# A change to a kernel

A Trainium2 kernel in raw Bass. Each change is traced through the code before it is run; then its result is given, and at the end why.

## The inputs

From the reference program:

~~~python
D_MODEL = 1024
BATCH = 1
SEQ = 256
DEPTH = 2
EPS = 1e-6
SB_HEADS = 8
SB_HEAD_DIM = D_MODEL // 16
SB_WIDTH = SB_HEADS * SB_HEAD_DIM
SB_BLOCK = 128
GLA_HEADS = 4
GLA_DV = D_MODEL // 8
GLA_DK = GLA_DV // 2
GLA_KW = GLA_HEADS * GLA_DK
GLA_VW = GLA_HEADS * GLA_DV
GLA_GATE_RANK = 16
GLA_GATE_NORM = 16.0
GLA_CHUNK = 64
AB_SPLITS = [SB_WIDTH, 2 * SB_WIDTH, 3 * SB_WIDTH,
             3 * SB_WIDTH + GLA_KW, 3 * SB_WIDTH + 2 * GLA_KW,
             3 * SB_WIDTH + 2 * GLA_KW + GLA_VW,
             3 * SB_WIDTH + 2 * GLA_KW + 2 * GLA_VW]
AB_IN = 3 * SB_WIDTH + 2 * GLA_KW + 2 * GLA_VW + GLA_GATE_RANK
AB_MIX = SB_WIDTH + GLA_VW
SGU_WIDTH = 2 * D_MODEL
SGU_GROUPS = 8
SGU_GROUP_DIM = SGU_WIDTH // SGU_GROUPS
SGU_CHUNK = 128
PEER_HEADS = 8
PEER_TOPK = 16
N_KEYS = 128
N_EXPERTS = N_KEYS * N_KEYS
PEER_QDIM = 256
PEER_QHALF = PEER_QDIM // 2
PEER_TOKEN_BLOCK = 128
kernel_name = "hybrid_sb_gla_sgu_peer"
_drawn_inputs = setup_inputs
def setup_inputs(seed: int = 0) -> dict:
    key = jax.random.key(seed)
    ks = jax.random.split(key, 20)
    n_even = (DEPTH + 1) // 2
    n_odd = DEPTH // 2
    nrm = jax.random.normal
    f32 = jnp.float32
    return {
        "x": nrm(ks[0], (BATCH, SEQ, D_MODEL), f32),
        "norm_mix": 1.0 + 0.02 * nrm(ks[1], (DEPTH, D_MODEL), f32),
        "norm_ffn": 1.0 + 0.02 * nrm(ks[2], (DEPTH, D_MODEL), f32),
        "ab_w_in": nrm(ks[3], (n_even, D_MODEL, AB_IN), f32) * D_MODEL ** -0.5,
        "ab_w_alpha2": nrm(ks[4], (n_even, GLA_GATE_RANK, GLA_KW), f32) * GLA_GATE_RANK ** -0.5,
        "ab_b_alpha2": 0.1 * nrm(ks[5], (n_even, GLA_KW), f32),
        "ab_gla_norm": 1.0 + 0.02 * nrm(ks[6], (n_even, GLA_VW), f32),
        "ab_w_out": nrm(ks[7], (n_even, AB_MIX, D_MODEL), f32) * AB_MIX ** -0.5,
        "c_w_in": nrm(ks[8], (n_odd, D_MODEL, 2 * SGU_WIDTH), f32) * D_MODEL ** -0.5,
        "c_v_norm": 1.0 + 0.02 * nrm(ks[9], (n_odd, SGU_WIDTH), f32),
        "c_w_spatial": nrm(ks[10], (n_odd, SGU_GROUPS, SGU_CHUNK, SGU_CHUNK), f32) * SGU_CHUNK ** -0.5,
        "c_b_spatial": 1.0 + 0.02 * nrm(ks[11], (n_odd, SGU_GROUPS, SGU_CHUNK), f32),
        "c_w_out": nrm(ks[12], (n_odd, SGU_WIDTH, D_MODEL), f32) * SGU_WIDTH ** -0.5,
        "peer_w_q": nrm(ks[13], (DEPTH, D_MODEL, PEER_HEADS * PEER_QDIM), f32) * D_MODEL ** -0.5,
        "peer_subkeys": nrm(ks[14], (DEPTH, PEER_HEADS, 2, N_KEYS, PEER_QHALF), f32) * PEER_QHALF ** -0.5,
        "peer_u": nrm(ks[15], (DEPTH, N_EXPERTS, D_MODEL), f32) * D_MODEL ** -0.5,
        "peer_v": nrm(ks[16], (DEPTH, N_EXPERTS, D_MODEL), f32) * PEER_HEADS ** -0.5,
        "final_norm": 1.0 + 0.02 * nrm(ks[17], (D_MODEL,), f32),
    }
def setup_inputs(seed=0):
    import zlib
    import numpy as np
    out = dict(_drawn_inputs(seed))
    spreads = {}
    factors = {}
    for name, (base, spread) in spreads.items():
        noise = np.random.default_rng([zlib.crc32(name.encode()), seed]).standard_normal(out[name].shape)
        drawn = base * np.exp(spread * noise) if base else spread * noise
        out[name] = __import__('jax').numpy.asarray(drawn.astype(out[name].dtype))
    for name, factor in factors.items():
        out[name] = (out[name] * factor).astype(out[name].dtype)
    return out
~~~

## The kernel

This version passes the check below. Parts that the changes do not touch are left out, as marked.

~~~python
import concourse.bass as bass
from concourse import mybir
from collections import namedtuple
from contextlib import ExitStack
P = 128
NBLK = 2
T = P * NBLK
D = 1024
KT = D // P
CH = 512
EPS = 1e-6
SBH, SBD = 8, 64
GH, GDK, GDV, GC = 4, 64, 128, 64
RANK = 16
GATE_NORM = 16.0
SGW, SGG, SGC = 2048, 8, 256
PH, TOPK, NK = 8, 16, 128
NE = PH * TOPK
NEG = -1.0e30
LOWEST = -3.0e38
SLOTS = 8
STEPS = NE
PARTS = 4
PHEADS = PH // PARTS
PQ = 2 * PHEADS
WB = 4
BATCHES = 6
N_CONSTS = 2
N_MASKS = 14
IDENT_MASKS = 2
MIX_COLS, GLA_COLS, ALPHA_COLS, BIAS_COLS = 0, 2 * KT, 2 * KT + GH, 2 * KT + GH + 2
GAIN_COLS = BIAS_COLS + SGG
VNORM_COLS = GAIN_COLS + 3 * KT
N_COLS = VNORM_COLS + SGW // P
LAST_COL = 11
VNORM_COL = 14
def banks_of(kind, args):
    return {"TRANSPOSE": lambda: 2 * len(args[0]), "PROJQK": lambda: 4, "PROJV": lambda: 1,
            "RANK": lambda: 1, "ALPHA": lambda: 1, "GQ": lambda: 1, "GK": lambda: 1, "GG": lambda: 1, "GV": lambda: 1,
            "KD": lambda: 2, "GS": lambda: NBLK, "KV": lambda: 2 if args[0] == 0 else 1, "SOUT": lambda: 1,
            "GLAREAD": lambda: 1, "GLAT": lambda: 1,
            "VEC": lambda: 2, "VVEC": lambda: 2,
            "QPROD": lambda: 1, "QDOT": lambda: 1,
            "ZPROJ": lambda: 1, "MIXG": lambda: 1, "MIXT": lambda: 1, "MIXO": lambda: 1,
            }.get(kind, lambda: 0)()
TAKES = {"HTAKE": "TRANSPOSE", "STAKE": "SOUT", "GLATAKE": "GLAT", "QTAKE": "QPROD", "DTAKE": "QDOT", "QMORE": "QPROD", "ZMORE": "ZPROJ", "OMORE": "MIXO",
         "ZTAKE": "ZPROJ", "GTAKE": "MIXG", "TTAKE": "MIXT", "OTAKE": "MIXO"}
PIECES_OF = {"QMORE": 4, "ZMORE": 2, "OMORE": 2}
def first_chunk_holds(layer, m):
    return layer == 0 and m == 0
def chunks_of(kind, args):
    if kind == "QPROD":
        layer, b, m, heads = args
        return int(layer == 1 or (b == 0 and not first_chunk_holds(layer, m)))
    if kind in ("GG", "GV"):
        return int(kind == "GG" and args[0] == 0)
    return {"PROJQK": 2, "GQ": 1, "WOUT": 2, "ZPROJ": 1, "MIXO": 2}.get(kind, 0)
def in_batch(i):
    if i < 2:
        return [(hd, 0, 0) for hd in range(4 * i, 4 * i + 4)]
    return [(hd, kb, 1) for hd in (2 * i - 4, 2 * i - 3) for kb in range(NBLK)]
STICK_BANK = (0, 1, 2, 3, 0, 1)
GAINS = ("ffn0", "ffn1", "final")
ALL = tuple(range(PHEADS))
TILES = 2 * PHEADS
Z_PIECES = 4
O_PIECES = 8
Z_ORDER = ((4, 5, 6, 7, 0, 1, 2, 3), (3, 2, 4, 5, 6, 7, 0, 1))
LOW_ROOMS = ((0, 1), (2, 3))
SCORES_ROOM, Z_HIGH_ROOM, Z_LOW_ROOM = 4, 5, 6
MORE_ROOMS = (7, 8)
N_ROOMS = 9
TK_PARTS = 6
def gather_with(layer, b, *schedules):
    behind = {}
    for step, stage in (entry for schedule in schedules for entry in schedule):
        behind.setdefault(step, []).append(stage)
    out, at = [("ACC", layer, b)], 0
    for step in range(STEPS):
        if step in behind or step + 1 == STEPS:
            out.append(("GATHER", layer, b, at, step + 1))
            out += behind.get(step, [])
            at = step + 1
    return out
def transposed(norm, *blocks):
    return [("TRANSPOSE", blocks, norm), ("HTAKE", blocks, norm)]
def scored(layer, b, m, heads):
    q = (layer, b, m, heads)
    return [("QPROD", *q)] + [("QMORE", *q, i) for i in range(1, 2 * len(heads))] + [("QTAKE", *q), ("QDOT", *q)]
def projected(at, layer, b, m, gap=2):
    q = (layer, b, m, ALL)
    steps = [int(at + gap * i) for i in range(TILES)]
    done = steps[-1] + 1
    return ([(steps[0], ("QPROD", *q))] + [(steps[i], ("QMORE", *q, i)) for i in range(1, TILES)]
            + [(done, ("QTAKE", *q)), (done + 1, ("QDOT", *q)), (done + 3, ("DTAKE", *q))])
def ranked_now(layer, b, hd):
    out = [("TOPK", layer, b, hd, part) for part in range(TK_PARTS)]
    return out[:4] + [("GEXP", layer, b, hd)] + out[4:]
def ranked(at, layer, b, hd, gap=1):
    out = [(at + gap * part, ("TOPK", layer, b, hd, part)) for part in range(TK_PARTS)]
    return out[:4] + [(at + gap * 4, ("GEXP", layer, b, hd))] + out[4:]
def normed(at, name, b):
    vec = [(at + 1, ("VEC", name, b))] if name in GAINS else []
    return [(at, ("NORM", name, (b,)))] + vec + [(at + 1, ("NMEAN", name, b)), (at + 2, ("NSCALE", name, b))]
def normed_now(name, *blocks):
    return [("NORM", name, blocks)] + [(part, name, b) for b in blocks for part in ("NMEAN", "NSCALE")]
def mixed(at, b, k):
    return [(at, ("MIXG", b, k)), (at + 2, ("GTAKE", b, k)), (at + 3, ("MIXT", b, k)), (at + 5, ("TTAKE", b, k))]
def trunk_for(b, gap, order, between={}):
    out = [(0, ("QKEYS", 1))] if b == 0 else []
    out += [(1, ("ADD", 0, b))] + normed(2, "mix1", b) + [(5, ("TRANSPOSE", (b,), "mix1")), (6, ("HTAKE", (b,), "mix1"))]
    at = 7
    for j in order:
        steps = [int(at + gap * q) for q in range(Z_PIECES)]
        out += [(steps[0], ("ZPROJ", b, j))] + [(steps[q], ("ZMORE", b, j, q)) for q in range(1, Z_PIECES)]
        end = steps[-1]
        at += gap * Z_PIECES
        out += [(end + 1, ("ZTAKE", b, j))]
        if j == 7:
            out += [(end + 2, ("VNORM", b)), (int(at), ("VVEC", b, 0)), (end + 4, ("VMEAN", b)), (end + 5, ("VSCALE", b, 0))]
        elif j < 4:
            if j == 0:
                out += [(int(at), ("VVEC", b, 1)), (int(at) + 1, ("VSCALE", b, 1))]
            if order[0] == 4:
                out += mixed(end, b, j)
            elif j == 0:
                for i, k in enumerate((2, 3, 0)):
                    out += mixed(int(at) + 2 + 2 * i, b, k)
            elif j == 1:
                out += mixed(end + 1, b, j)
        if j in between:
            out += projected(at, 1, *between[j], gap)
            at += gap * TILES
    for n in range(2):
        steps = [int(at + gap * q) for q in range(O_PIECES)]
        out += [(steps[0], ("MIXO", b, n))] + [(steps[q], ("OMORE", b, n, q)) for q in range(1, O_PIECES)]
        at += gap * O_PIECES
        out += [(steps[-1] + 2, ("OTAKE", b, n))]
    at = steps[-1] + 2
    out += normed(at + 1, "ffn1", b) + [(at + 4, ("TRANSPOSE", (b,), "ffn1")), (at + 5, ("HTAKE", (b,), "ffn1"))]
    return sorted(out + projected(at + 5, 1, b, 0, 1.5) + ranked(at + 14, 1, b, 0), key=lambda entry: entry[0])
def ranks_for(b):
    return (ranked(0, 1, b, 1) + projected(1, 1, b, 1, 1.5) + ranked(12, 1, b, 2, 2) + ranked(25, 1, b, 3, 2)
            + ranked(39, 1, b, 4, 2) + ranked(52, 1, b, 5, 2) + ranked(68, 1, b, 6, 2) + ranked(83, 1, b, 7, 2))
def parts_for(b):
    return ranks_for(b) + projected(25, 1, b, 2) + projected(53, 1, b, 3)
def parts_of_layer0():
    out = [(0, ("SOUT", 1)), (1, ("STAKE", 1)), (1, ("GLASTAT", 1)), (2, ("GLAMEAN", 1)), (3, ("GLAOUT", 1)),
           (4, ("GLAT", 1)), (5, ("GLATAKE", 1)), (6, ("SPATIAL",)), (20, ("CAUSAL",))]
    out += [(step, ("OUT", 1, n, q)) for n, steps in enumerate(((2, 3, 6, 7), (4, 5, 8, 9))) for q, step in enumerate(steps)]
    out += ranked(0, 0, 0, 1) + [(10, ("OADD", 1))] + normed(11, "ffn0", 1)
    out += [(15, ("TRANSPOSE", (1,), "ffn0")), (16, ("HTAKE", (1,), "ffn0"))]
    return (out + projected(12, 0, 0, 1, 1) + ranked(20, 0, 0, 2) + ranked(26, 0, 0, 3)
            + projected(27, 0, 0, 2) + ranked(38, 0, 0, 4, 2) + projected(38, 0, 1, 1, 5) + ranked(50, 0, 0, 5, 2)
            + projected(56, 0, 1, 2, 3) + projected(68, 0, 0, 3, 1.5) + ranked(77, 0, 0, 6) + projected(76, 0, 1, 0, 4)
            + ranked(85, 0, 0, 7, 2) + projected(91, 0, 1, 3, 4) + ranked(97, 0, 1, 0, 2) + ranked(108, 0, 1, 1, 2)
            + ranked(120, 0, 1, 2))
def rest_of_layer0():
    return (ranked(2, 0, 1, 3, 2) + ranked(14, 0, 1, 4, 2) + ranked(26, 0, 1, 5, 2) + ranked(37, 0, 1, 6, 2)
            + ranked(48, 0, 1, 7, 2))
PLAN = ([("COLS",)] + normed_now("mix0", 0) + normed_now("mix0", 1) + transposed("mix0", 0, 1)
        + [("PROJQK",), ("STICKZ", 0), ("STICKZ", 1), ("SOFT", 0), ("SOFTLN", 0), ("LOG", 0), ("SOFT", 1), ("SOFTLN", 1),
           ("LOG", 1), ("PROJV", 0), ("RANK",), ("STICKE", 0), ("ALPHA",), ("STICKE", 1), ("GQ",), ("GK",),
           ("GG", 0), ("KD",), ("GG", 1), ("GS",), ("GV", 0), ("QKEYS", 0), ("WOUT",), ("SOUT", 0), ("STAKE", 0), ("KV", 0),
           ("OUT", 0, 0, 0), ("OUT", 0, 0, 1), ("GLAREAD", 0), ("OUT", 0, 1, 0), ("OUT", 0, 1, 1),
           ("GLASTAT", 0), ("GLAMEAN", 0), ("GLAOUT", 0), ("GLAT", 0), ("GLATAKE", 0), ("OUT", 0, 0, 2), ("OUT", 0, 0, 3), ("OUT", 0, 1, 2), ("OUT", 0, 1, 3),
           ("VEC", "ffn0", 0), ("STICKZ", 2), ("STICKZ", 3), ("OADD", 0), *normed_now("ffn0", 0),
           ("TRANSPOSE", (0,), "ffn0"), ("HTAKE", (0,), "ffn0")]
        + scored(0, 0, 0, (0,)) + [("DTAKE", 0, 0, 0, (0,)), ("STICKZ", 4), ("STICKZ", 5), ("SOFT", 2, 3, 4, 5)]
        + ranked_now(0, 0, 0)
        + [("SOFTLN", 2, 3, 4, 5), ("GV", 1), ("PROJV", 1), ("LOG", 2, 3, 4, 5)] + scored(0, 0, 0, (1,))[:-1]
        + [("STICKE", 2), ("STICKE", 3), ("KV", 1), ("QDOT", 0, 0, 0, (1,)), ("DTAKE", 0, 0, 0, (1,)),
           ("STICKE", 4), ("STICKE", 5), ("GLAREAD", 1)]
        + gather_with(0, 0, parts_of_layer0())
        + gather_with(0, 1, trunk_for(0, 1.9, Z_ORDER[0]), rest_of_layer0())
        + gather_with(1, 0, ranks_for(0), trunk_for(1, 1.6, Z_ORDER[1], {4: (0, 2), 0: (0, 3)}))
        + gather_with(1, 1, [(1, ("ADD", 1, 0))], parts_for(1), normed(14, "final", 0) + [(16, ("STORE", 0))])
        + [("FINISH",)])
IDS_ORDER = {stage[1:]: k for k, stage in enumerate(s for s in PLAN if s[0] == "GEXP")}
Place = namedtuple("Place", "bank chunk x_writes banks")
def walk():
    bank = chunk = x_writes = 0
    banks, chunks = {}, {}
    for kind, *args in PLAN:
        first = (TAKES[kind], *args[:PIECES_OF.get(kind, len(args))]) if kind in TAKES else (kind, *args)
        banks[kind, *args] = banks[first] if kind in TAKES else bank
        if first == (kind, *args):
            shared = kind == "QPROD" and args[0] == 0 and args[1] == 1 and args[2] > 0
            chunks[first] = chunks["QPROD", 0, 0, *args[2:]] if shared else chunk
        yield kind, args, Place(banks[kind, *args], chunks.get(first, chunk), x_writes, banks)
        bank += banks_of(kind, args)
        chunk += chunks_of(kind, args)
        x_writes += kind in ("ADD", "OADD") or (kind == "OTAKE" and args[1] == 1)
def half_uses(kind, args, places):
    if kind == "ZPROJ":
        return (places["ZMORE", *args, 1], places["ZMORE", *args, 3])
    if kind == "MIXO":
        return tuple(places["OMORE", *args, q] for q in (1, 3, 5, 7))
    if kind == "QPROD":
        last = (0, 1, *args[2:]) if args[0] == 0 else args
        done = places["QMORE", *last, TILES - 1] if len(args[3]) == PHEADS else places["QTAKE", *args]
        return (done, done)
    return None
def weight_rooms():
    places = {stage: at for at, stage in enumerate(PLAN)}
    last_mix = [max(places["MIXT", b, k] for k in range(4)) for b in range(NBLK)]
    spans = {SCORES_ROOM: [(places["TOPK", 0, 1, PH - 1, TK_PARTS - 1], places["VEC", "final", 0])]}
# ... lines 208 to 217 left out
    for kind, args, at in walk():
        for i in range(chunks_of(kind, args)):
# ... lines 220 to 222 left out
            for half in range(2):
                if uses is None:
                    room, wait = 2 * (n % 2) + half, "used"
                    used_until[room] = places["OUT", 1, i, 3] if kind == "WOUT" else places[name]
                elif name in kept and half in kept_halves[kept[name]]:
                    room, wait = homes[kept[name]][half], None
# ... lines 229 to 235 left out
                    choice = []
                    for r in range(N_ROOMS):
                        free_from, ok = used_until[r], r < SCORES_ROOM
                        for a, z in spans.get(r, ()):
                            if a < begin and until < z:
                                free_from, ok = max(free_from, a), True
                        if ok and free_from < begin and r not in pinned:
                            choice.append((free_from, r))
                    forced = name == ("ZPROJ", 0, 2) and half == 0
                    free_from, room = max(choice, key=lambda c: c[1]) if forced else min(choice)
                    wait = "used" if used_until[room] == free_from else "span"
                    used_until[room] = end
                if wait:
                    fills[room] += 1
                place.append(room)
                number.append(fills[room])
                new.append(wait)
                if half in kept_halves.get(name, ()):
                    pinned.add(room)
            rooms.append(place)
            numbers.append(number)
            fresh.append(new)
            homes[name] = place
    return rooms, numbers, fresh
ROOMS, FILLS, LOADS = weight_rooms()
HALVES = {}
for _stage in PLAN:
    if (_stage[0] == "ZMORE" and _stage[3] == 1) or (_stage[0] == "OMORE" and _stage[3] in (1, 3, 5)):
        HALVES[_stage] = len(HALVES) + 1
BANKS = {}
QUERIES = {}
for _kind, _args, _at in walk():
    BANKS[_kind, *_args] = _at.bank
    if _kind == "QPROD":
        QUERIES[*_args,] = len(QUERIES) % 3
def trunk(nc, x_in, cols, ab_w_in, ab_w_rank, ab_w_alpha2, ab_w_out, c_w_in, c_spatial, c_w_out,
          peer_w_q, peer_keys, peer_uv, out):
    f32, i32, u32 = mybir.dt.float32, mybir.dt.int32, mybir.dt.uint32
    ALU = mybir.AluOpType
    ACT = mybir.ActivationFunctionType
    AX = mybir.AxisListType
    ctx = ExitStack()
    with ctx:
        def sb(name, shape, dt=f32):
            return ctx.enter_context(nc.sbuf_tensor(name, shape, dt))
        def sem(name):
            return ctx.enter_context(nc.semaphore(name))
        x = sb("x", [P, NBLK, D])
        h = sb("h", [P, NBLK, D])
        hT = sb("hT", [P, KT, T])
        mixT = sb("mixT", [P, KT, T])
        weights = sb("weights", [P, 2, KT, CH])
        more = sb("more", [P, 2, KT // 2, CH])
        ring = sb("ring", [P, SLOTS, 2 * D])
        z = sb("z", [P, 2 * SGW])
        scores = sb("scores", [P, 2 * PH * NK])
        scores1 = sb("scores1", [P, 2 * PH * NK])
        stick_masks = sb("stick_masks", [P, 4, P])
        last_decay = sb("last_decay", [P, 2])
        consts = sb("consts", [P, N_COLS])
        keysT = sb("keysT", [P, 2 * PH, NK])
        spatialT = sb("spatialT", [P, SGG, P])
        queries = sb("queries", [P, 3, CH])
        diag = sb("diag", [P, SLOTS, P])
        ident = sb("ident", [P, P])
        digits = sb("digits", [P, TOPK])
        w_alpha = sb("w_alpha", [RANK, GH * GDK])
# ... lines 303 to 321 left out
        acc = [ctx.enter_context(nc.psum_tensor(f"acc{k}", [P, CH], f32)) for k in range(4)]
        work = [ctx.enter_context(nc.psum_tensor(f"work{k}", [P, CH], f32)) for k in range(WB)]
        def slots(k, n=1):
            return ring[:, :, :].rearrange("p a b -> p (a b)")[:, k * D:(k + n) * D]
# ... lines 326 to 331 left out
        before = stick_masks[:, 2, :]
# ... lines 333 to 406 left out
        def await_bank(eng, n):
            eng.wait_ge(full[n % WB], n // WB + 1)
            return work[n % WB]
        def claim_bank(eng, n):
            if n >= WB:
                eng.wait_ge(free[n % WB], n // WB)
            return work[n % WB]
        def await_chunk(eng, n, halves=(0, 1)):
            for half in halves:
                eng.wait_ge(chunk_in[ROOMS[n][half]], 16 * FILLS[n][half])
            return [wide_rooms[ROOMS[n][k // 4]][:, k % 4, :] for k in range(KT)]
        def first_step(layer, b):
            return (2 * layer + b) * STEPS
        def score_rows(layer, b, hd, n=1):
            if (layer, b, hd) == (0, 0, 0):
                return first_scores
            rows = scores1 if (layer, b) == (0, 1) else scores
            return rows[:, 2 * hd * NK:2 * (hd + n) * NK]
        def head_of(tile, b, hd):
            return tile[:, b, hd * TOPK:(hd + 1) * TOPK]
        def halves(bank, n=2):
            return bank[:, :].rearrange("p (j t) -> p j t", j=n)
# ... lines 429 to 431 left out
        def _(sp):
            norms = 0
            room_used = {}
            def filled(n):
                return full[n % WB], n // WB + 1
# ... lines 437 to 450 left out
            for kind, args, at in walk():
# ... lines 452 to 458 left out
                elif kind == "PROJQK":
                    for j in range(2):
                        load_chunk(chunk + j, ab_w_in[j], 2 * [filled(bank + 2 * j + 1)])
                    sp.dma_start(w_rank[:, :, :], ab_w_rank).then_inc(consts_in, 16)
                elif kind == "PROJV" and args[0] == 0:
                    for half in range(2):
                        sp.dma_start(v_chunk[half], ab_w_in[2][:, 4 * half:4 * half + 4, :]).then_inc(v_chunk_in[half], 16)
# ... lines 466 to 469 left out
                elif kind == "GG" and args[0] == 0:
                    load_chunk(chunk, ab_w_in[5], 2 * [filled(BANKS["GG", 1])])
                elif kind == "WOUT":
                    for n in range(2):
                        load_chunk(chunk + n, ab_w_out[n], 2 * [(out_full, 3 + n)])
# ... lines 475 to 482 left out
                elif kind == "QKEYS":
                    if args[0]:
                        sp.wait_ge(*filled(BANKS["QDOT", 0, 1, 3, ALL]))
                    else:
                        sp.wait_ge(act_out, 2)
# ... lines 488 to 509 left out
        def _(pool):
            made = [0]
            def after(ins):
                made[0] += 1
                ins.then_inc(masks, 1)
# ... lines 515 to 537 left out
            for kind, args, at in walk():
# ... lines 539 to 551 left out
                elif kind == "GATHER":
                    layer, b, i0, i1 = args
                    for step in range(i0, i1):
                        t = first_step(layer, b) + step
                        pool.wait_ge(experts_ready, 1 + IDS_ORDER[layer, b, step // TOPK])
                        if t == 2:
                            n = BANKS["GV", 1]
                            pool.wait_ge(full[n % WB], n // WB + 1)
                        elif t == 4:
# ... lines 561 to 568 left out
                        pool.indirect_dma_start(
                            ring[:, t % SLOTS, :], None, uv_rows,
                            bass.IndirectOffsetOnAxis(ap=experts[:, b, step:step + 1], axis=0))\
                            .then_inc(row_in[t % SLOTS], 16)
        @block.scalar
        def _(act):
            links = [0]
            seen = {"dve": 0, "norm": 0, "root": 0}
            def link(ins):
                links[0] += 1
                ins.then_inc(act_link, 1)
                act.wait_ge(act_link, links[0])
            def await_dve():
                seen["dve"] += 1
                act.wait_ge(dve_out, seen["dve"])
            def norm(b, x_writes):
                k = seen["norm"]
                seen["norm"] += 1
                if k < NBLK:
                    act.wait_ge(x_in_sem[b], 16)
                else:
                    act.wait_ge(x_ready, x_writes)
                nc.scalar.activation(h[:, b, :], x[:, b, :], ACT.Square,
                                     accum_out=squares[:, k:k + 1]).then_inc(sq_ready, 1)
            def norm_root():
                k = seen["root"]
                seen["root"] += 1
                act.wait_ge(mean_ready, k + 1)
                nc.scalar.activation(roots[:, 1, k:k + 1], roots[:, 0, k:k + 1], ACT.Sqrt).then_inc(root_ready, 1)
            def take_hT(n, b):
                for half in range(2):
                    w = await_bank(act, n + half)
                    nc.scalar.activation(hT[:, half * 4:half * 4 + 4, b * P:(b + 1) * P], halves(w, 4), ACT.Copy)\
                        .then_inc(free[(n + half) % WB], 1)
            act.dma_start(w_alpha[:, :], ab_w_alpha2).then_inc(consts_in, 16)
            def stick_soft(batches):
                for i in batches:
                    act.wait_ge(scores_full, i + 1)
                    last = nc.scalar.activation(stick[i], acc[STICK_BANK[i]][:, :], ACT.Abs)
                link(last)
                for i in batches:
                    last = nc.scalar.activation(stick[i], stick[i], ACT.Exp, scale=-1.0)
                link(last)
            def stick_ln(batches):
                for i in batches:
                    nc.scalar.activation(stick[i], stick[i], ACT.Ln, bias=1.0).then_inc(soft_ready, 1)
            def stick_prob(i):
                act.wait_ge(exp_ready, i + 1)
                w = acc[STICK_BANK[i]]
                if i < 2:
                    dst = prob0[:, 4 * i:4 * i + 4, :].rearrange("p j t -> p (j t)")
                else:
                    dst = prob1[:, 2 * i - 4:2 * i - 2].rearrange("p j k t -> p (j k t)")
                nc.scalar.activation(dst, w[:, :], ACT.Exp).then_inc(prob_ready, 1)
            for kind, args, at in walk():
# ... lines 624 to 725 left out
                elif kind == "GATHER":
                    layer, b, i0, i1 = args
                    for step in range(i0, i1):
                        k = (first_step(layer, b) + step) % SLOTS
                        act.wait_ge(dots_done, first_step(layer, b) + step + 1)
                        link(nc.scalar.activation(gelus[:, k:k + 1], dots[:, k:k + 1], ACT.Gelu))
                        link(nc.scalar.activation(gelus[:, k:k + 1], gelus[:, k:k + 1], ACT.Copy,
# ... lines 733 to 771 left out
        def _(dve):
# ... lines 773 to 775 left out
            def link(ins):
                links[0] += 1
                ins.then_inc(dve_link, 1)
                dve.wait_ge(dve_link, links[0])
            def await_act():
                seen["act"] += 1
                dve.wait_ge(act_out, seen["act"])
            def norm_mean():
                k = seen["norm"]
                seen["norm"] += 1
                dve.wait_ge(sq_ready, k + 1)
                nc.vector.tensor_scalar(roots[:, 0, k:k + 1], squares[:, k:k + 1], 1.0 / D, EPS, ALU.mult, ALU.add)\
                    .then_inc(mean_ready, 1)
# ... lines 789 to 811 left out
            def take_keys(n0):
                dve.wait_ge(masks, N_MASKS)
                w = halves(await_bank(dve, n0))
                for j in range(2):
                    for r in range(2):
                        rows = slice(64 * r, 64 * r + 64)
                        last = nc.vector.tensor_copy(kz[rows, 2 * j + r, :], w[rows, j, :])
                last.then_inc(free[n0 % WB], 1)
            q_raw, k_raw = scT[:, 0].rearrange("p j t -> p (j t)"), scT[:, 1].rearrange("p j t -> p (j t)")
            def gla_decay():
                await_act()
                link(nc.vector.scalar_tensor_tensor(la, za, 0.0, t1, ALU.min, ALU.subtract))
                for j in range(2):
                    last = nc.vector.tensor_tensor_scan(bc[:, j * T:(j + 1) * T], resets[:, :], la[:, j * T:(j + 1) * T],
                                                        0.0, ALU.mult, ALU.add)
                link(last)
                shape = [P, 2 * T // GC, GC]
                bcc = bc.rearrange("p (c t) -> p c t", t=GC)
                nc.vector.tensor_tensor(t1.rearrange("p (c t) -> p c t", t=GC), bcc[:, :, GC - 1:GC].to_broadcast(shape),
                                        bcc, ALU.subtract).then_inc(dve_out, 1)
            def gla_take(n, dst):
                w = await_bank(dve, n)
                link(nc.vector.tensor_copy(dst, w[:, :]))
                dve.sem_inc(free[n % WB], 1)
            def gla_silu(n, b):
                await_act()
                link(nc.vector.tensor_tensor(gg[b], gg[b], work[n % WB][:, :], ALU.mult))
                dve.sem_inc(free[n % WB], 1)
# ... lines 840 to 870 left out
            def gla_mean(b):
                await_act()
                nc.vector.tensor_scalar(gla_stat[:, b, 1, :], gla_stat[:, b, 0, :], 1.0 / GDV, EPS, ALU.mult, ALU.add)\
                    .then_inc(dve_out, 1)
            def gla_norm(n, b):
                await_act()
                link(nc.vector.reciprocal(gla_stat[:, b, 1, :], gla_stat[:, b, 2, :]))
                w = work[n % WB]
                for hd in range(GH):
                    cols = slice(hd * GDV, (hd + 1) * GDV)
                    last = nc.vector.scalar_tensor_tensor(og[b][:, cols], w[:, cols], gla_stat[:, b, 1, hd:hd + 1],
                                                          gg[b][:, cols], ALU.mult, ALU.mult)
                last.then_inc(free[n % WB], 1)
            def stick_log(i):
                dve.wait_ge(soft_ready, i + 1)
                w, s = acc[STICK_BANK[i]], stick[i]
                shape = [P, 4, P] if i < 2 else [P, 2, P]
                own = s.rearrange("p (j t) -> p j t", t=P) if i < 2 else s.rearrange("p (j k t) -> p j k t", k=2, t=P)[:, :, 1, :]
                last = nc.vector.scalar_tensor_tensor(s, w[:, :], 0.0, s, ALU.max, ALU.add)
                link(last)
                nc.vector.tensor_tensor(own, own, before.unsqueeze(1).to_broadcast(shape), ALU.mult).then_inc(log_ready, 1)
            def stick_mask(i):
                dve.wait_ge(sums_full, i + 1)
                w = acc[STICK_BANK[i]]
                shape = [P, 4, P] if i < 2 else [P, 2, P]
                own = halves(w, 4) if i < 2 else w[:, :].rearrange("p (j k t) -> p j k t", k=2, t=P)[:, :, 1, :]
                nc.vector.tensor_tensor(own, own, beyond.unsqueeze(1).to_broadcast(shape), ALU.add).then_inc(exp_ready, 1)
            def top_first(values, out_v, out_i, rows):
                for k in range(rows):
                    last = nc.vector.max(out_v[:, k, 0:8], values[:, k, :])
                link(last)
                for k in range(rows):
                    nc.vector.max_index(out_i[:, k, 0:8], out_v[:, k, 0:8], values[:, k, :])
                for k in range(rows):
                    last = nc.vector.match_replace(values[:, k, :], out_v[:, k, 0:8], values[:, k, :], LOWEST)
                link(last)
            def top_second(values, out_v, out_i, rows):
                for k in range(rows):
                    last = nc.vector.max(out_v[:, k, 8:16], values[:, k, :])
                link(last)
                for k in range(rows):
                    last = nc.vector.max_index(out_i[:, k, 8:16], out_v[:, k, 8:16], values[:, k, :])
                link(last)
            def pair_sums(rows):
                shape = [P, TOPK, TOPK]
                link(nc.vector.tensor_tensor(rows.rearrange("p (a c) -> p a c", a=TOPK),
                                             top[:, 0, :].unsqueeze(2).to_broadcast(shape),
                                             top[:, 1, :].unsqueeze(1).to_broadcast(shape), ALU.add))
            def ranks():
                nc.vector.tensor_scalar(digit[:, 0, :], where[:, :], 4, None, ALU.logical_shift_right)
                nc.vector.tensor_scalar(digit[:, 1, :], where[:, :], 15, None, ALU.bitwise_and)
                link(nc.vector.tensor_copy(topf[:, :, :], topi[:, :, :]))
                link(nc.vector.tensor_copy(digitf[:, :, :], digit[:, :, :]))
            def pick(rows, q):
                hot = rows.rearrange("p (n a) -> p n a", a=TOPK)
                shape = [P, TOPK, TOPK]
                link(nc.vector.tensor_tensor(hot, digitf[:, q, :].unsqueeze(2).to_broadcast(shape),
                                             digits[:, :].unsqueeze(1).to_broadcast(shape), ALU.is_equal))
                link(nc.vector.tensor_tensor(hot, hot, topf[:, q, :].unsqueeze(1).to_broadcast(shape), ALU.mult))
                link(nc.vector.tensor_reduce(picked[:, q, :], hot, AX.X, ALU.add))
            def expert_ids(layer, b, hd):
                link(nc.vector.tensor_scalar(picked[:, 0, :], picked[:, 0, :], float(NK), float(layer * NK * NK),
                                             ALU.mult, ALU.add))
                nc.vector.tensor_tensor(head_of(experts, b, hd), picked[:, 0, :], picked[:, 1, :], ALU.add)\
                    .then_inc(experts_ready, 1)
            def gate_shift(b, hd):
                nc.vector.tensor_tensor(head_of(gates, b, hd), best[:, :], best[:, 0:1].to_broadcast([P, TOPK]),
                                        ALU.subtract).then_inc(gate_shifted, 1)
            def gate_norm(layer, b, hd):
                g = head_of(gates, b, hd)
                dve.wait_ge(gate_exp, 1 + IDS_ORDER[layer, b, hd])
                link(nc.vector.tensor_reduce(gsum[:, 0:1], g, AX.X, ALU.add))
                link(nc.vector.reciprocal(gsum[:, 1:2], gsum[:, 0:1]))
                link(nc.vector.tensor_tensor(g, g, gsum[:, 1:2].to_broadcast([P, TOPK]), ALU.mult))
            for kind, args, at in walk():
# ... lines 946 to 999 left out
                elif kind == "NSCALE":
                    norm_scale(args[1], args[0])
                elif kind == "DTAKE":
                    layer, b, m, heads = args
                    for hd in heads:
# ... lines 1005 to 1029 left out
                elif kind == "GATHER":
                    layer, b, i0, i1 = args
                    for step in range(i0, i1):
                        t = first_step(layer, b) + step
                        k = t % SLOTS
                        dve.wait_ge(row_in[k], 16 * (t // SLOTS + 1))
# ... lines 1036 to 1094 left out
        def _(pe):
            seen = {"norm": 0}
            def transpose(dst, src):
                return nc.tensor.matmul(dst, src, ident[:, :], is_transpose=True, start=True, stop=True)
            def make_hT(n, b):
                seen["norm"] += 1
                pe.wait_ge(h_ready, seen["norm"])
                for half in range(2):
                    w = claim_bank(pe, n + half)
                    for c in range(4):
                        k = half * 4 + c
                        last = transpose(w[:, c * P:(c + 1) * P], h[:, b, k * P:(k + 1) * P])
                    last.then_inc(full[(n + half) % WB], 1)
            def fill_transposed(n, src):
                w = claim_bank(pe, n)
                for c in range(4):
                    last = transpose(w[:, c * P:(c + 1) * P], src[:, c * P:(c + 1) * P])
                last.then_inc(full[n % WB], 1)
            def spread(n0, col):
                pe.wait_ge(cols_in, 16)
                for n in range(2):
                    w = claim_bank(pe, n0 + n)
                    for i in range(4):
                        at = col + 4 * n + i
                        last = nc.tensor.matmul(w[:, i * P:(i + 1) * P], consts[:, at:at + 1].to_broadcast([P, P]),
                                                ident[:, :], start=True, stop=True)
                    last.then_inc(full[(n0 + n) % WB], 1)
            def own_copies(n, count):
                for k in range(n, n + count):
                    pe.wait_ge(free[k % WB], k // WB + 1)
            def wide(n, wt, cols, tiles=range(CH // P)):
                width = cols.stop - cols.start
                per = CH // width
                for i, t in enumerate(tiles):
                    if i % per == 0:
                        w = claim_bank(pe, n + i // per)
                    dst = w[:, i % per * width:(i % per + 1) * width]
                    for k in range(KT):
                        last = nc.tensor.matmul(dst, wt[k][:, t * P:(t + 1) * P], hT[:, k, cols],
                                                start=(k == 0), stop=(k == KT - 1))
                    if i % per == per - 1 or i == len(tiles) - 1:
                        last.then_inc(full[(n + i // per) % WB], 1)
            def tall(n, chunk, src, b, q=0, pieces=1):
                ks = range(q * KT // pieces, (q + 1) * KT // pieces)
                wt = await_chunk(pe, chunk, sorted({k // 4 for k in ks}))
                w = work[n % WB] if q else claim_bank(pe, n)
                for k in ks:
                    last = nc.tensor.matmul(w[:, :], src[:, k, b * P:(b + 1) * P], wt[k],
                                            start=(k == 0), stop=(k == KT - 1))
                if q == pieces - 1:
                    last.then_inc(full[n % WB], 1)
                elif q == pieces // 2 - 1:
                    last.then_inc(half_used, 1)
            def query_tile(n, chunk, layer, b, m, heads, i=0):
                if first_chunk_holds(layer, m):
                    pe.wait_ge(first_chunk_in, 16)
                    wt = [first_chunk[:, k, :] for k in range(KT)]
                else:
                    wt = await_chunk(pe, chunk)
                w = work[n % WB] if i else claim_bank(pe, n)
                t = 2 * heads[0] + i
                for k in range(KT):
                    last = nc.tensor.matmul(w[:, i * P:(i + 1) * P], wt[k][:, t * P:(t + 1) * P],
                                            hT[:, k, b * P:(b + 1) * P], start=(k == 0), stop=(k == KT - 1))
                if i == 2 * len(heads) - 1:
                    last.then_inc(full[n % WB], 1)
            def sgu_out(n, chunk, b, q=0):
# ... lines 1162 to 1165 left out
                each = 2 * KT // O_PIECES
                wt = await_chunk(pe, chunk + i, (each * q % KT // 4,))
                w = work[n % WB] if q else claim_bank(pe, n)
                for k in range(each * q, each * (q + 1)):
                    last = nc.tensor.matmul(w[:, :], mixT1[:, kh * KT + k % KT, :], wt[k % KT],
                                            start=(k == 0), stop=(k == 2 * KT - 1))
                if q == O_PIECES - 1:
# ... lines 1173 to 1175 left out
            def values(n, b):
                w = claim_bank(pe, n)
                for half in range(2):
                    pe.wait_ge(v_chunk_in[half], 16)
                    for k in range(4):
                        kk = 4 * half + k
                        last = nc.tensor.matmul(w[:, :], hT[:, kk, b * P:(b + 1) * P], v_chunk[half][:, k, :],
                                                start=(kk == 0), stop=(kk == KT - 1))
                last.then_inc(full[n % WB], 1)
            def gate_input(n):
                w = claim_bank(pe, n)
                pe.wait_ge(consts_in, 16 * N_CONSTS)
                for k in range(KT):
                    last = nc.tensor.matmul(w[0:RANK, 0:T], w_rank[:, k, :], hT[:, k, :], start=(k == 0), stop=(k == KT - 1))
                last.then_inc(full[n % WB], 1)
            def gate_logits(n):
                w = claim_bank(pe, n)
                for j in range(2):
                    last = nc.tensor.matmul(w[:, j * T:(j + 1) * T], w_alpha[:, j * P:(j + 1) * P], alphaT[:, :],
                                            start=True, stop=True)
                last.then_inc(full[n % WB], 1)
            def gla_keys(n0):
                pe.wait_ge(gla_in, 1)
                for k in range(2):
                    w = claim_bank(pe, n0 + k)
                    pairs = [(c, j) for c in ((0, 1) if k == 0 else (2,)) for j in range(2)]
                    for at, (c, j) in enumerate(pairs):
                        last = transpose(w[:, at * P:(at + 1) * P], kdz[:, c, j, :])
                    last.then_inc(full[(n0 + k) % WB], 1)
            def gla_sums(n0, chunks):
                for n, c in enumerate(chunks, n0):
                    w = claim_bank(pe, n)
                    for j in range(2):
                        last = nc.tensor.matmul(w[:, j * T:(j + 1) * T], kd[:, c, j, :],
                                                v_g[c // 2][:, j * T:(j + 1) * T], start=True, stop=True)
                    last.then_inc(full[n % WB], 1)
            def gla_scores(n0):
                for b in range(NBLK):
                    w = claim_bank(pe, n0 + b)
                    for hd in range(GH):
                        last = nc.tensor.matmul(w[:, hd * P:(hd + 1) * P], kin[:, hd // 2, b * P:(b + 1) * P],
                                                qz[:, hd, b * P:(b + 1) * P], start=True, stop=True)
                    last.then_inc(full[(n0 + b) % WB], 1)
            def gla_values(n, b):
                w = claim_bank(pe, n)
                for k in range(KT):
                    if k % (KT // 2) == 0:
                        pe.wait_ge(gv_chunk_in, 16 * (2 * k // KT + 1))
                    last = nc.tensor.matmul(w[:, :], hT[:, k, b * P:(b + 1) * P], gv_chunk[:, k, :],
                                            start=(k == 0), stop=(k == KT - 1))
                last.then_inc(full[n % WB], 1)
# ... lines 1227 to 1240 left out
            def stick_score(i):
                if i == 4:
                    pe.wait_ge(x_ready, 1)
                w = acc[STICK_BANK[i]]
                for k, (hd, kb, qb) in enumerate(in_batch(i)):
                    last = nc.tensor.matmul(w[:, k * P:(k + 1) * P], kz[:, hd, kb * P:(kb + 1) * P],
                                            qT[:, hd // 2, qb * P:(qb + 1) * P],
                                            start=(k == 0), stop=True, skip_group_check=True)
                last.then_inc(scores_full, 1)
            def stick_sums(i):
                pe.wait_ge(masks, N_MASKS)
                pe.wait_ge(log_ready, i + 1)
                w, s = acc[STICK_BANK[i]], stick[i]
                last = nc.tensor.matmul(w[:, :], suffix[:, 0, :], s, start=False, stop=True, skip_group_check=True)
                if i >= 2:
                    for j in range(2):
                        last = nc.tensor.matmul(w[:, 2 * j * P:(2 * j + 1) * P], suffix[:, 1, :],
                                                s[:, (2 * j + 1) * P:(2 * j + 2) * P], start=False, stop=True,
                                                skip_group_check=True)
                last.then_inc(sums_full, 1)
            def stick_out(n, b):
                pe.wait_ge(prob_ready, BATCHES if b else 2)
                w = claim_bank(pe, n)
                for j in range(4):
                    for r in range(2):
                        hd = 2 * j + r
                        rows, cols = slice(64 * r, 64 * r + 64), slice(hd * SBD, (hd + 1) * SBD)
                        for kb in range(b + 1):
                            prob = prob1[:, hd, kb, :] if b else prob0[:, hd, :]
                            last = nc.tensor.matmul(w[rows, j * P:(j + 1) * P], v_sb[:, kb, cols], prob,
                                                    start=(kb == 0), stop=(kb == b))
                last.then_inc(full[n % WB], 1)
            pe.wait_ge(masks, IDENT_MASKS)
            for kind, args, at in walk():
                bank, chunk = at.bank, at.chunk
                if kind == "PROJQK":
                    for k in range(2):
                        wide(bank + 2 * k, await_chunk(pe, chunk + k), slice(0, T))
                elif kind == "PROJV":
                    values(bank, args[0])
                elif kind == "STICKZ":
                    if args[0] == 0:
                        own_copies(at.banks["PROJQK",], 4)
                    stick_score(args[0])
                elif kind == "STICKE":
                    stick_sums(args[0])
                elif kind == "RANK":
                    gate_input(bank)
                elif kind == "ALPHA":
                    own_copies(at.banks["RANK",], 1)
                    gate_logits(bank)
                elif kind == "GQ":
                    wide(bank, await_chunk(pe, chunk), slice(0, T), range(0, 2))
                elif kind == "GK":
                    wide(bank, await_chunk(pe, at.chunk - 1), slice(0, T), range(2, 4))
                elif kind == "GG":
                    tall(bank, chunk - args[0], hT, args[0])
                elif kind == "GV":
                    gla_values(bank, args[0])
                elif kind == "KD":
                    gla_keys(bank)
                elif kind == "GS":
                    gla_scores(bank)
                elif kind == "KV":
                    own_copies(at.banks["KD",], 2)
                    own_copies(BANKS["GV", args[0]], 1)
                    gla_sums(bank, (0, 1) if args[0] == 0 else (2,))
                elif kind == "SOUT":
                    own_copies(at.banks["PROJV", args[0]], 1)
                    stick_out(bank, args[0])
                elif kind == "GLAREAD":
                    own_copies(BANKS["GV", args[0]], 1)
                    gla_out(bank, args[0])
                elif kind == "GLAT":
                    b = args[0]
                    own_copies(at.banks["GLAREAD", b], 1)
                    fill_transposed(bank, og[b])
                elif kind == "OUT":
                    b, n, q = args
                    own_copies(BANKS["GLAT" if q >= 2 else "SOUT", b], 1)
                    wt = await_chunk(pe, at.chunk - 2 + n, (q // 2,))
                    for k in range(q * KT // 4, (q + 1) * KT // 4):
                        last = nc.tensor.matmul(acc[2 * b + n][:, :], mixT[:, k, b * P:(b + 1) * P], wt[k],
                                                start=(k == 0), stop=(k == KT - 1))
                    if q == 3:
                        last.then_inc(out_full, 1)
                elif kind == "TRANSPOSE":
                    for k, b in enumerate(args[0]):
                        make_hT(bank + 2 * k, b)
                elif kind == "HTAKE":
                    own_copies(bank, 2 * len(args[0]))
                elif kind == "QPROD":
                    query_tile(bank, chunk, *args)
                elif kind == "QMORE":
                    query_tile(bank, chunk, *args)
                elif kind == "QDOT":
                    layer, b, m, heads = args
                    pe.wait_ge(keys_in, 16 * (layer + 1))
                    own_copies(BANKS["QPROD", *args], 1)
                    w = claim_bank(pe, bank)
                    for t in range(2 * len(heads)):
                        last = nc.tensor.matmul(w[:, t * P:(t + 1) * P], queries[:, QUERIES[*args,], t * P:(t + 1) * P],
                                                keysT[:, 4 * m + 2 * heads[0] + t, :], start=True, stop=True)
                    last.then_inc(full[bank % WB], 1)
                elif kind == "ACC":
                    layer, b = args
                    pe.wait_ge(x_ready, at.x_writes)
                    if (layer, b) == (0, 0):
                        pe.wait_ge(prob_ready, BATCHES)
                    for n in range(2):
                        nc.tensor.matmul(acc[2 * b + n][:, :], ident[:, :], x[:, b, n * CH:(n + 1) * CH],
                                         start=True, stop=True)
                elif kind == "GATHER":
                    layer, b, i0, i1 = args
                    for step in range(i0, i1):
                        pe.wait_ge(diag_ready, first_step(layer, b) + step + 1)
                        k = (first_step(layer, b) + step) % SLOTS
                        for n in range(2):
                            last = nc.tensor.matmul(acc[2 * b + n][:, :], diag[:, k, :],
                                                    ring[:, k, D + n * CH:D + (n + 1) * CH],
                                                    start=False, stop=True, skip_group_check=True)
                            if n == 0 and first_step(layer, b) + step + 1 == first_step(2, 0):
                                last.then_inc(first_half_full, 1)
                        last.then_inc(rows_used, 1)
# ... lines 1365 to 1391 left out
def kernel(**inputs):
# ... lines 1393 to 1396 left out
    def chunks(w):
        k, n = w.shape
        return w.reshape(k // D, KT, P, n // CH, CH).transpose(0, 3, 2, 1, 4)
# ... lines 1400 to 1420 left out
    for name, a in laid.items():
        a = _np.ascontiguousarray(a)
        arrays[f"in_{name}"] = a
        args.append(nc.dram_tensor(f"in_{name}", a.shape, _mybir.dt.from_np(a.dtype), kind="ExternalInput").ap())
    out = nc.dram_tensor("out", (1, T, D), _mybir.dt.float32, kind="ExternalOutput").ap()
# ... lines 1426 to 1429 left out
~~~

## The check

Each version is built for the chip and then run in the instruction-level simulator with its race detector on. The run must end, and the outputs must be finite and agree with the reference within bounds. A version can fail by a data race, a semaphore race, a deadlock, NaN or inf, wrong values, a read of memory that it has not written, or a refusal by the build. The simulator fills memory that was never written with NaN and refuses most reads of bytes that still belong to an earlier tile.

## Change 1, to the kernel above

~~~diff
--- before.py
+++ after.py
@@ -147,9 +147,9 @@
 def parts_of_layer0():
     out = [(0, ("SOUT", 1)), (1, ("STAKE", 1)), (1, ("GLASTAT", 1)), (2, ("GLAMEAN", 1)), (3, ("GLAOUT", 1)),
            (4, ("GLAT", 1)), (5, ("GLATAKE", 1)), (6, ("SPATIAL",)), (20, ("CAUSAL",))]
-    out += [(step, ("OUT", 1, n, q)) for n, steps in enumerate(((2, 3, 6, 7), (4, 5, 8, 9))) for q, step in enumerate(steps)]
-    out += ranked(0, 0, 0, 1) + [(10, ("OADD", 1))] + normed(11, "ffn0", 1)
-    out += [(15, ("TRANSPOSE", (1,), "ffn0")), (16, ("HTAKE", (1,), "ffn0"))]
+    out += [(step, ("OUT", 1, n, q)) for n, steps in enumerate(((2, 5, 8, 10), (20, 22, 25, 27))) for q, step in enumerate(steps)]
+    out += ranked(0, 0, 0, 1) + [(28, ("OADD", 1))] + normed(29, "ffn0", 1)
+    out += [(33, ("TRANSPOSE", (1,), "ffn0")), (34, ("HTAKE", (1,), "ffn0"))]
     return (out + projected(12, 0, 0, 1, 1) + ranked(20, 0, 0, 2) + ranked(26, 0, 0, 3)
             + projected(27, 0, 0, 2) + ranked(38, 0, 0, 4, 2) + projected(38, 0, 1, 1, 5) + ranked(50, 0, 0, 5, 2)
             + projected(56, 0, 1, 2, 3) + projected(68, 0, 0, 3, 1.5) + ranked(77, 0, 0, 6) + projected(76, 0, 1, 0, 4)
@@ -168,9 +168,9 @@
            ("TRANSPOSE", (0,), "ffn0"), ("HTAKE", (0,), "ffn0")]
         + scored(0, 0, 0, (0,)) + [("DTAKE", 0, 0, 0, (0,)), ("STICKZ", 4), ("STICKZ", 5), ("SOFT", 2, 3, 4, 5)]
         + ranked_now(0, 0, 0)
-        + [("SOFTLN", 2, 3, 4, 5), ("GV", 1), ("PROJV", 1), ("LOG", 2, 3, 4, 5)] + scored(0, 0, 0, (1,))[:-1]
-        + [("STICKE", 2), ("STICKE", 3), ("KV", 1), ("QDOT", 0, 0, 0, (1,)), ("DTAKE", 0, 0, 0, (1,)),
+        + [("SOFTLN", 2, 3, 4, 5), ("GV", 1), ("PROJV", 1), ("LOG", 2, 3, 4, 5), ("STICKE", 2), ("KV", 1), ("STICKE", 3),
            ("STICKE", 4), ("STICKE", 5), ("GLAREAD", 1)]
+        + scored(0, 0, 0, (1,)) + [("DTAKE", 0, 0, 0, (1,))]
         + gather_with(0, 0, parts_of_layer0())
         + gather_with(0, 1, trunk_for(0, 1.9, Z_ORDER[0]), rest_of_layer0())
         + gather_with(1, 0, ranks_for(0), trunk_for(1, 1.6, Z_ORDER[1], {4: (0, 2), 0: (0, 3)}))
~~~

### Trace

1. The diff.
- Hunk 1, `parts_of_layer0`: OUT (1,0,q) goes to steps 2, 5, 8, 10 and OUT (1,1,q) from 4, 5, 8, 9 to 20, 22, 25, 27 (acc[2], acc[3], w_out chunks, `out_full`). OADD 1 moves 10→28, `normed("ffn0", 1)` 11→29 and TRANSPOSE/HTAKE 15/16→33/34 (x, h, hT, work banks, `full`, `free`).
- Hunk 2, PLAN: STICKE 2..5, KV 1 and GLAREAD 1 now precede the whole of scored(0,0,0,(1,)) and its DTAKE. Work bank numbers are permuted.

2. Hunk 2, banks. Counting `banks_of` from the start: mix0 TRANSPOSE 0-3, PROJQK 4-7, PROJV 8, RANK 9, ALPHA 10, GQ 11, GK 12, GG 13, KD 14-15, GG 16, GS 17-18, GV 19, SOUT 20, KV 21-22, GLAREAD 23, GLAT 24, VEC 25-26, TRANSPOSE 27-28, QPROD 29, QDOT 30, GV 31, PROJV 32. New order: KV 33, GLAREAD 34, QPROD 35, QDOT 36. Does any claim meet an open bank? 33 needs 29 free, taken by QTAKE; 34 needs 30 free, taken by DTAKE (0,). 35 needs 31, and KV's `own_copies(BANKS["GV", args[0]], 1)` already waited for that. 36 needs 32, a PROJV bank whose copy depends on no later PE work in the printed lines. The hunk closes for banks. `gla_carry` and `gla_out` are left out.

3. Hunk 2, sticks. STICKE 3 now follows KV 1. `stick_sums` waits `log_ready >= i + 1`, and all LOG stages precede it. Batches 2..5 use acc 2, 3, 0, 1, each finished with one `sums_full` in index order. Closed.

4. Hunk 1, chunk index. OUT reads `await_chunk(pe, at.chunk - 2 + n, (q // 2,))`, where `at.chunk` is the running counter. Chunks: PROJQK 0-1, GQ 2, GG 3, WOUT 4-5, counter 6. QPROD (0,0,0,...) adds 0, since the first chunk holds it. QPROD (0,0,1,ALL) at step 12 adds one: counter 7. OUT (1,0,q) ends at step 10, so it reads 6 - 2 + 0 = 4, right. OUT (1,1,q) at steps 20..27 reads 7 - 2 + 1 = 6, the chunk of peer_w_q, not chunk 5 of ab_w_out. At step 27 OUT is listed before the QPROD of the same step, so it still reads 6. Chunk 6 is kept until the last QMORE of (0,1,1), step 73, so the read is of finite data that is merely the wrong weight. This is a value fault in acc[3], x block 1.

5. Hunk 1, banks in the gather. SOUT 37 at step 0 and GLAT 38 at step 4. QPROD (0,0,1) at step 12 takes 39, its last tile is at step 19, QTAKE at 20. QDOT at 21 takes 40, DTAKE at 23. QPROD (0,0,2) at step 27 takes 41, with the default gap of 2: tiles at 27, 29, ..., 41, QTAKE at 42. `normed(29, "ffn0", 1)` includes VEC because "ffn0" is in GAINS: step 30, banks 42 and 43. TRANSPOSE at 33 takes 44 and 45.

6. Can bank 45 be claimed? `make_hT(44, 1)` first waits `h_ready`, satisfiable by NSCALE at 31, then claims 44: work[0], `free[0] >= 11`, whose last user 40 is released by DTAKE at 23. Half 1 claims 45: work[1], `eng.wait_ge(free[n % WB], n // WB)` = `free[1] >= 11`. Uses of work[1] so far are 1, 5, ..., 37, ten releases, and 41, the eleventh. Use 41 is the open QPROD.

7. Who releases 41? QTAKE, after `full[1] >= 41 // 4 + 1 = 11`. That increment is in `query_tile` only `if i == 2 * len(heads) - 1`, i = 7, placed at step 41. PE's own program reaches step 41 only after TRANSPOSE at 33, and a wait in that stage holds the engine. At step 33 only tiles 0..3 were issued. `free[1]` stays at 10.

8. Was the former placement subject to the same cycle? Formerly VEC at step 12 came first in its step and took 39, 40; QPROD 41; TRANSPOSE at 15 took 42 and 43. Those reuse 38 and 39, neither the open QPROD. The cycle is new.

9. Weight rooms. WOUT chunk 5 sits in rooms 2, 3 until OUT (1,1,3); chunk 6 can take rooms 0, 1, free after step 10. Chunk 7's QPROD comes after OUT (1,1,3) in step 27, so rooms 2, 3 qualify. `weight_rooms` and `load_chunk` are partly left out; no refusal shows in what is printed.

10. Weighing. Two faults stand: the wrong chunk for OUT (1,1), which would show only when outputs are compared, and the self-wait of PE on work[1] in the gather of layer 0, block 0. The latter holds on every schedule and prevents the run from ending, so the forecast is a hang.

Verdict before the run: it deadlocks (chance of passing: 2 in 100).

### Result

The version deadlocked.

~~~text
DeadlockException: Deadlock detected!
simulate(): machine quiescent with 31 timeline(s) still parked — deadlock:
  core 0 I-10080: parked on SemWait { wait: SyncWait { sync_type: semaphore, id: 105, ant_name: Some("bank_free1"), wait_mode: sem_ge_imm, wait_value: Some(11), wait_reg: None }, receive_overhead_ns: 29 }
  core 0 I-101: parked on SemWait { wait: SyncWait { sync_type: semaphore, id: 100, ant_name: Some("bank_full0"), wait_mode: sem_ge_imm, wait_value: Some(15), wait_reg: None }, receive_overhead_ns: 0 }
  core 0 I-3172: parked on SemWait { wait: SyncWait { sync_type: semaphore, id: 101, ant_name: Some("bank_full1"), wait_mode: sem_ge_imm, wait_value: Some(12), wait_reg: None }, receive_overhead_ns: 8 }
[cut]
~~~

## Trying a fix

Steps 6 and 7 found the wait: I-10080 on `bank_free1` for 11 is the claim of bank 45; I-3172 on `bank_full1` for 12 awaits its fill. TRANSPOSE must follow the last QMORE, at step 33. Step 4's wrong `at.chunk` needs WOUT's own index. The message is cut.

~~~diff
--- before.py
+++ after.py
@@ -150,5 +150,5 @@
     out += [(step, ("OUT", 1, n, q)) for n, steps in enumerate(((2, 5, 8, 10), (20, 22, 25, 27))) for q, step in enumerate(steps)]
     out += ranked(0, 0, 0, 1) + [(28, ("OADD", 1))] + normed(29, "ffn0", 1)
-    out += [(33, ("TRANSPOSE", (1,), "ffn0")), (34, ("HTAKE", (1,), "ffn0"))]
+    out += [(34, ("TRANSPOSE", (1,), "ffn0")), (35, ("HTAKE", (1,), "ffn0"))]
     return (out + projected(12, 0, 0, 1, 1) + ranked(20, 0, 0, 2) + ranked(26, 0, 0, 3)
             + projected(27, 0, 0, 2) + ranked(38, 0, 0, 4, 2) + projected(38, 0, 1, 1, 5) + ranked(50, 0, 0, 5, 2)
@@ -267,4 +267,6 @@
 for _kind, _args, _at in walk():
     BANKS[_kind, *_args] = _at.bank
+    if _kind == "WOUT":
+        OUT_CHUNK = _at.chunk
     if _kind == "QPROD":
         QUERIES[*_args,] = len(QUERIES) % 3
@@ -1319,5 +1321,5 @@
                     b, n, q = args
                     own_copies(BANKS["GLAT" if q >= 2 else "SOUT", b], 1)
-                    wt = await_chunk(pe, at.chunk - 2 + n, (q // 2,))
+                    wt = await_chunk(pe, OUT_CHUNK + n, (q // 2,))
                     for k in range(q * KT // 4, (q + 1) * KT // 4):
                         last = nc.tensor.matmul(acc[2 * b + n][:, :], mixT[:, k, b * P:(b + 1) * P], wt[k],
~~~

`TILES` is 4, so the open QPROD gets its last tile at step 33 and QTAKE at 34. TRANSPOSE at 34 can then claim bank 45, and HTAKE at 35 follows QTAKE. QDOT keeps bank 46, which needs NSCALE's release of 42. `OUT_CHUNK` is 4, so the late OUT reads chunk 5. The remaining risk is storage shared in left-out lines, such as a buffer reused before the later OUT; that seems smaller than the two cured faults. Chance of passing: 84 in 100.

The patched version passed the check.

The run confirms the two mends together; neither was tested alone, and the patched version was not run on a chip. The lines in which NSCALE releases bank 42 and QTAKE releases bank 41 are left out, so those two releases rest on the passing run. The patch cures both faults and gives up one step: TRANSPOSE and HTAKE of block 1 move to 34 and 35. "TRANSPOSE must follow the last QMORE" holds for this bank numbering only: with VEC placed before the QPROD at step 27, TRANSPOSE would still take 44 and 45, but the open QPROD would be 43.

## Why change 1 failed

The rule is the code's own: PE runs its stages in PLAN order, and `claim_bank` cannot give out a use while the use four earlier is open. Before the change, the TRANSPOSE took 42 and 43, which needed only 38 and 39 released; the open QPROD was 41. The same semaphore waits would hang a chip (not run).

The second rule is that `at.chunk` is a running counter, so `at.chunk - 2 + n` names the WOUT chunks only while no stage since WOUT has added one. Formerly every OUT (1,n,q) stood by step 9, ahead of the QPROD at step 12.

The trace in hindsight. The forecast was right, with the right cause; steps 6 and 7 decided it. The trace's tile count is false: `PHEADS = PH // PARTS` is 2, so `TILES` is 4.
Step 4: "the last QMORE of (0,1,1), step 73" is step 53.
Step 5: "last tile is at step 19, QTAKE at 20" is 15 and 16, with QDOT at 17 and DTAKE at 19; "tiles at 27, 29, ..., 41, QTAKE at 42" is 27 to 33 and 34.
Step 6: "DTAKE at 23" is 19.
Step 7: "i = 7, placed at step 41" is i = 3, step 33, where TRANSPOSE stands before that QMORE in the list; "tiles 0..3 were issued" is 0..2.
The wrong chunk of step 4 follows from the code. PE's program passes those OUT stages before it parks at step 33, but the run ended before any outputs were compared, so the fault was not observed; the patched version lacks it, through `OUT_CHUNK + n`. Steps 2 and 9 leaned partly on left-out lines.

To carry over. When a transpose is moved in a schedule over a ring of four work banks, number the uses and check that the use four earlier is filled before the claim in PE's own order, down to list order within one step, and that its release on another engine waits for nothing that PE does after the claim. The release may be listed later: in the patch QTAKE stands after TRANSPOSE within step 34. Compute the tile count from its constants. When a stage is moved past another that advances a running counter, check every index taken from that counter.
